# A change to a kernel

A Trainium2 kernel in Tile. Each change is traced through the code before it is run; then its result is given, and at the end why.

## The inputs

From the reference program:

~~~python
D_MODEL = 1024
BATCH = 1
SEQ = 512
DEPTH = 2
DEC_BATCH = 1
DEC_SEQ = 64
PAST_LEN = 512
CHUNK = 64
Q_BLOCK = 128
N_AB_LAYERS = (DEPTH + 1) // 2
N_SB_LAYERS = DEPTH // 2
N_SUB = 3
DN_HEADS = 8
DN_DK = 64
DN_DV = 64
DN_WIDTH = DN_HEADS * DN_DK
DN_CONV = 4
SC_WIDTH = D_MODEL // 2
SC_CONV = 3
AB_PROJ = 3 * DN_WIDTH + DN_HEADS * DN_DV + 2 * DN_HEADS + 3 * SC_WIDTH
AB_OUT = DN_HEADS * DN_DV + SC_WIDTH
SB_HEADS = 16
SB_DH = D_MODEL // SB_HEADS
SB_WIDTH = SB_HEADS * SB_DH
D_FF = 2816
NORM_EPS = 1e-6
kernel_name = 'hybrid_gdn_shortconv_stickbreak_stream_step'
~~~

The reference program's inputs, by name, type and shape:

~~~text
x_prompt: float32 [1, 512, 1024]
x_sample: float32 [1, 64, 1024]
c_prompt: float32 [1, 1024]
c_sample: float32 [1, 1024]
state_delta: float32 [1, 1, 8, 64, 64]
state_qkv_conv: float32 [1, 1, 3, 1536]
state_sconv: float32 [1, 1, 2, 512]
cache_k: float32 [1, 1, 16, 512, 64]
cache_v: float32 [1, 1, 16, 512, 64]
norm_g: float32 [2, 3, 1024]
ada_w: float32 [2, 1024, 9216]
ada_b: float32 [2, 9216]
ff_w_in: float32 [2, 2, 1024, 5632]
ff_w_out: float32 [2, 2, 2816, 1024]
ab_w_in: float32 [1, 1024, 3600]
ab_conv_qkv: float32 [1, 4, 1536]
dn_A_log: float32 [1, 8]
dn_dt_bias: float32 [1, 8]
dn_norm_g: float32 [1, 64]
sc_conv: float32 [1, 3, 512]
ab_w_out: float32 [1, 1024, 1024]
sb_w_qkv: float32 [1, 1024, 3072]
sb_w_out: float32 [1, 1024, 1024]
final_g: float32 [1024]
~~~

## The kernel

This version passes the check below. Parts that the changes do not touch are left out, as marked.

~~~python
from contextlib import ExitStack
import concourse.bass as bass
import concourse.tile as tile
from concourse import mybir
from concourse._compat import with_exitstack
import concourse._compat as _compat
def _warn_once_fixed(msg, *args, **kwargs):
    kwargs.pop("level", None)
    pass
_compat.warn_once_per_call_stack = _warn_once_fixed
_compat.log.warn_once_per_call_stack = _warn_once_fixed
try:
    import concourse.bass as _b
    _b.log.warn_once_per_call_stack = _warn_once_fixed
except Exception:
    pass
F32 = mybir.dt.float32
F32R = mybir.dt.float32r
BF = mybir.dt.bfloat16
I32 = mybir.dt.int32
AF = mybir.ActivationFunctionType
OP = mybir.AluOpType
AX = mybir.AxisListType
P = 128
NT = 576
NPR = 512
HALF = ((0, 288), (288, 576))
GROUPS = (((0, 288, 0),), ((288, 512, 0), (512, 576, 1)))
D = 1024
FF = 2816
CHUNKS = ((0, 8), (8, 8), (16, 6))
EPS = 1e-6
FIRST = "f0 00 f1 01 f2 s 02 f3 t 10 03 11 12 f4 13 04 14 f5 05 15 f6 06 16 f7 07 17"
RAW = 582
CV = 579
SOFF = 515
SEM = 200.0
SLACK = 500.0
LOV = ((),())
PK = ((1,5),(0,1))
LOLAG = 0
DSH = ((2, 4, 6), (1, 4, 6))
def plan():
    out = []
    def two(tiles):
        n = max(1, len(tiles) // 2)
        out.append([tiles[:n], tiles[n:]] if len(tiles) > 1 else [tiles])
    def ffn(f):
        for j0, nj in CHUNKS:
            for j in range(j0, j0 + nj):
                two([("in", f, tuple(range(8)), j * P), ("in", f, tuple(range(8)), FF + j * P)])
            ks = tuple(range(j0, j0 + nj))
            for ms in outs(nj):
                two([("out", f, ks, m * P) for m in ms])
    k8 = tuple(range(8))
    ffn(0)
    col = {"ab": "ab"}
    for i in range(4):
        col[f"q{i}"] = i * P
        col[f"k{i}"] = 512 + i * P
        col[f"v{i}"] = 1024 + i * P
        col[f"z{i}"] = 1536 + i * P
        col[f"B{i}"] = 2064 + i * P
        col[f"C{i}"] = 2576 + i * P
        col[f"x{i}"] = 3088 + i * P
    for pr in MIX0:
        two([("ab", 0, k8, col[n]) for n in pr])
    for ks in ABO:
        for ms in outs(len(ks)):
            two([("abo", 0, ks, m * P) for m in ms])
    ffn(1)
    ffn(2)
    for pr in MIX1:
        two([("sb", 0, k8, {"q": 0, "k": 1024, "v": 2048}[n[0]] + int(n[1:]) * P) for n in pr])
    for ks in SBO:
        for ms in outs(len(ks)):
            two([("sbo", 0, ks, m * P) for m in ms])
    ffn(3)
    return out
_m0 = ("ab k0 q0 v0 z0 C0 k1 x0 q1 v1 z1 z2 k2 q2 B0 C1 v2 x1 k3 C2 q3 v3 z3 x2 B1 C3 x3 B2 B3").split()
MIX0 = [tuple(_m0[i:i + 2]) for i in range(0, len(_m0), 2)]
_m1 = [f"{c}{i}" for i in range(8) for c in "qkv"]
MIX1 = [(_m1[i], _m1[i + 1]) for i in range(0, 24, 2)]
SBO = ((0, 1, 2, 3, 4), (5, 6, 7))
ABO = ((4, 5, 6, 7), (0, 1, 2, 3))
def blocks(gr):
    return sum(len(t[2]) for t in gr)
def outs(nk):
    n = 2 if nk > 4 else (4 if nk > 2 else 8)
    return [tuple(range(m, m + n)) for m in range(0, 8, n)]
class Model:
    def __init__(self):
        self.t = {"PE": 0.0, "DVE": 0.0, "ACT": 0.0, "POOL": 0.0, "SP": 0.0, "DMA": 0.0}
        self.w, self.r, self.base, self.ring = {}, {}, {}, {}
        self.table = None
    @staticmethod
    def region(ap):
        v = ap.ap
        if str(ap.space) == bass.MemoryType.DRAM:
            return 0, 1 << 40, 0, 1
        p, lo = divmod(ap.offset, v[0][0])
        return lo, lo + sum(abs(s) * (n - 1) for s, n in v[1:]) + 1, p, p + v[0][1]
    @staticmethod
    def size(ap):
        n = 1
        for _, c in ap.ap[1:]:
            n *= c
        return n
    def _end(self, table, ap, eng=None):
        lo, hi, p, q = self.region(ap)
        return max((e if eng is None else e + (130.0 if eng == f else SEM) for a, b, c, d, f, e in
                    table.get(ap.tensor.name, ()) if a < hi and lo < b and c < q and p < d), default=0.0)
    def ready(self, *aps):
        return max(self._end(self.w, ap) for ap in aps)
    def alloc(self, key, bufs, name):
        ring = self.ring.setdefault(key, [])
        if len(ring) >= bufs:
            old = ring.pop(0)
            ends = [row[-1] for t in (self.w, self.r) for row in t.pop(old, ())]
            self.base[name] = max(ends, default=0.0)
        ring.append(name)
    def free(self, key, bufs):
        ring = self.ring.get(key, [])
        if len(ring) < bufs:
            return 0.0
        return max((row[-1] for t in (self.w, self.r) for row in t.get(ring[0], ())), default=0.0)
    def issue(self, eng, outs, ins, cost):
        start = self.t[eng]
        for ap in ins:
            start = max(start, self._end(self.w, ap, eng))
            if str(ap.space) == bass.MemoryType.PSUM:
                ends = [row[-1] + SEM for row in self.r.get(ap.tensor.name, ()) if row[4] != eng]
                start = max([start] + ends)
        for ap in outs:
            start = max(start, self._end(self.w, ap), self._end(self.r, ap), self.base.get(ap.tensor.name, 0.0))
        end = start + cost
        self.t[eng] = end
        self.mark(outs, ins, end, eng)
        return end
    def mark(self, outs, ins, end, eng):
        for table, aps in ((self.w, outs), (self.r, ins)):
            for ap in aps:
                lo, hi, p, q = self.region(ap)
                rows = table.setdefault(ap.tensor.name, [])
                rows[:] = [x for x in rows if not (lo <= x[0] and x[1] <= hi and p <= x[2] and x[3] <= q)]
                rows.append((lo, hi, p, q, eng, end))
class Eng:
    def __init__(self, model, name, eng):
        self.m, self.name, self.eng = model, name, eng
    def __getattr__(self, op):
        real = getattr(self.eng, op)
        def call(*args, **kw):
            r = real(*args, **kw)
            aps = [x for x in args if hasattr(x, "tensor")]
            out = kw.get("out", aps[0])
            ins = aps[0 if "out" in kw else 1:] + [x for k, x in kw.items() if k not in ("out", "accum_out") and hasattr(x, "tensor")]
            outs = [out] + ([kw["accum_out"]] if "accum_out" in kw else [])
            if op == "activation" and args[2] not in (AF.Copy, AF.Identity, AF.Square, self.m.table):
                self.m.table = args[2]
                self.m.t["ACT"] += 1283.0
            self.m.issue(self.name, outs, ins, self.cost(op, out, ins))
            return r
        return call
    def cost(self, op, out, ins):
        n = Model.size(out)
        ps = any(str(x.space) == bass.MemoryType.PSUM for x in ins + [out])
        if self.name == "PE":
            if op == "transpose":
                return 107.0
            if ins[0].dtype == F32:
                return max(27.0, n * 1.667)
            return max(107.0, n * 0.417 + 3.0)
        if self.name == "ACT":
            return n * 0.833 + (51.0 if ps else 95.0)
        if self.name == "POOL":
            if op == "tensor_tensor" or op in ("tensor_mul", "tensor_add", "tensor_sub"):
                return n * 2.1 + 90.0
            return n * 1.0 + 90.0
        f = 130.0 if any(Model.size(x) == 1 for x in ins) and n > 1 else 65.0
        if op == "tensor_reduce":
            n = Model.size(ins[0])
        if op == "reciprocal":
            return n * 6.25 + 65.0
        if op in ("tensor_scalar", "tensor_copy", "memset") and not ps:
            return n * 0.52 + f
        return n * 1.04 + f
class Ring:
    def __init__(self, model, pool, bufs=1):
        self.m, self.pool, self.bufs = model, pool, bufs
    def tile(self, shape, dt, name, bufs=None):
        kw = {"bufs": bufs} if bufs else {}
        t = self.pool.tile(shape, dt, name=name, **kw)
        self.m.alloc((id(self), name), bufs or self.bufs, t.tensor.name)
        return t
    def free(self, name, bufs=None):
        return self.m.free((id(self), name), bufs or self.bufs)
class Sched:
    def __init__(self, model, room):
        self.m, self.room = model, room
        self.tasks = []
        self.running = False
    @property
    def clock(self):
        return self.m.t["PE"]
    def spawn(self, gen, at=0.0, low=False):
        t = [at, gen, False, low]
        self.tasks.append(t)
        self.tasks.sort(key=lambda v: v[3])
        return t
    def _step(self, t):
        self.running = True
        try:
            t[0] = next(t[1])
        except StopIteration:
            t[2] = True
            self.tasks.remove(t)
        self.running = False
    def tick(self):
        if self.running:
            return
        while True:
            due = [t for t in self.tasks if t[0] <= self.clock]
            if not due or self.room() > self.clock:
                return
            self._step(due[0])
    def finish(self, t):
        self.until(lambda: t[2])
    def until(self, done):
        while not done():
            u = min(self.tasks, key=lambda v: v[0])
            self.m.t["PE"] = max(self.clock, u[0], self.room())
            self._step(u)
@with_exitstack
def encoder_step(ctx: ExitStack, tc: tile.TileContext, a, o):
    nc = tc.nc
    M = Model()
# ... lines 237 to 243 left out
    base = Ring(M, ctx.enter_context(tc.tile_pool(name="base", bufs=1)), 1)
    wst = Ring(M, ctx.enter_context(tc.tile_pool(name="wst", bufs=3)), 3)
    wsp = Ring(M, ctx.enter_context(tc.tile_pool(name="wsp", bufs=4)), 4)
    psum = Ring(M, ctx.enter_context(tc.tile_pool(name="psum", bufs=4, space=bass.MemoryType.PSUM)), 4)
    S = Sched(M, lambda: psum.free("a"))
    dram = Ring(M, ctx.enter_context(tc.tile_pool(name="dram", bufs=2, space=bass.MemoryType.DRAM)), 2)
    ctx.enter_context(tc.manual_schedule())
    V, A, G, T = (Eng(M, n, e) for n, e in (("DVE", nc.vector), ("ACT", nc.scalar), ("POOL", nc.gpsimd),
                                            ("PE", nc.tensor)))
    def dma(out, in_, eng="SP"):
        (nc.sync if eng == "SP" else nc.scalar).dma_start(out, in_)
        outs, ins = ([x] if hasattr(x.tensor, "bufs") else [] for x in (out, in_))
        ap = (outs or ins)[0]
        start = M.issue(eng, outs, ins, 60.0)
        M.t["DMA"] = max(M.t["DMA"], start + 1300.0) + 4.0 * ap.ap[0][1] * Model.size(ap) / 300.0
        M.mark(outs, ins, M.t["DMA"] + 700.0, eng)
    NSM = a["small"].shape[1]
    x = base.tile([P, 8, NT], F32, name="x")
    small = base.tile([P, NSM], F32, name="small")
    cm = base.tile([P, 6, P], F32, name="cm")
    XH = base.tile([P, 8, NT], F32R, name="XH")
    XL = base.tile([P, 8, NT], F32R, name="XL")
    mod = base.tile([P, 2, 9, 8, 2], F32, name="mod")
    ones = base.tile([P, P], F32, name="ones")
# ... lines 268 to 288 left out
    def w_dma():
        if nxt[0] < len(grans):
            i, g = grans[nxt[0]]
            nxt[0] += 1
            n = blocks(pairs[i][g]) * P
            t = wst.tile([P, 1024], F32, name="stage")
            st[i, g] = t
            dma(t[:, :n], bass.AP(tensor=a["w"].tensor, offset=a["w"].offset + offs[i, g],
                                                ap=[[n, P], [1, n]]))
    def w_prep(i, g, E=None):
        if i >= len(pairs) or g >= len(pairs[i]):
            return
        h, l = wsp.tile([P, 1024], F32R, name="wh"), wsp.tile([P, 1024], F32R, name="wl")
        wt.setdefault(i, []).append((h, l))
        s = st.pop((i, g))
        n = blocks(pairs[i][g]) * P
        A.activation(h[:, :n], s[:, :n], AF.Copy)
        E = E or G if E or share[0] and M.t["POOL"] + 1.1 * n < M.t["DVE"] else V
        E.tensor_sub(l[:, :n], s[:, :n], h[:, :n].bitcast(F32))
        if not paused[0]:
            w_dma()
    pos = [0]
    def dense(evacs, ks=None, inter=False, mid=None):
# ... lines 312 to 315 left out
        for half, (t0, t1) in enumerate(HALF):
            if half == 1 and mid:
                mid()
            for q in range(n):
# ... lines 320 to 331 left out
                def mm(g, k):
# ... lines 333 to 337 left out
                    H, L = (XH, XL) if ks is None else SRC
                    if f:
                        ps[g] = psum.tile([P, 288], F32, name="d")
# ... lines 341 to 357 left out
    def dense_first(evacs, feed):
        pos[0] = 2
        ps = {}
        def mm(q, kt):
            for half, (t0, t1) in enumerate(HALF):
                for g in range(2):
                    wh, wl = wt[q][g]
                    c = kt * P
                    if (q, g, half) not in ps:
                        ps[q, g, half] = psum.tile([P, 288], F32, name="da"[q])
                    T.matmul(ps[q, g, half], wh[:, c:c + P], XH[:, kt, t0:t1], start=kt == 0, stop=False)
                    T.matmul(ps[q, g, half], wh[:, c:c + P], XL[:, kt, t0:t1], start=False, stop=False)
                    T.matmul(ps[q, g, half], wl[:, c:c + P], XH[:, kt, t0:t1], start=False, stop=kt == 7)
        for step in FIRST.split():
            if step[0] == "f":
                feed(int(step[1]))
# ... lines 374 to 389 left out
    SRC = [None, None]
    def rsqrt(v, y, t):
        V.tensor_scalar(y.bitcast(I32), v.bitcast(I32), -0.5, float(0x5F1FFFF9), op0=OP.mult, op1=OP.add)
        d = 3.17e-7
        for c1, c2 in ((0.703952253 * 2.38924456, -0.703952253), (1.5 * (1 + d), -0.5 * (1 + d))):
            V.tensor_mul(t, y, y)
            V.scalar_tensor_tensor(t, t, c2, v, op0=OP.mult, op1=OP.mult)
            V.scalar_tensor_tensor(y, t, c1, y, op0=OP.add, op1=OP.mult)
    acc = {}
    def stats(pool, m, half, E=G):
        t0, t1 = HALF[half]
        if m == 0:
            acc[half] = pool.tile([P, 288], F32, name=f"acc{half}")
            A.activation(acc[half], x[:, 0, t0:t1], AF.Square)
            return
        q = pool.tile([P, 288], F32, name="sq", bufs=2)
        A.activation(q, x[:, m, t0:t1], AF.Square)
        if m < 7:
            E.tensor_add(acc[half], acc[half], q)
        else:
            acc["last", half] = q
    def norm_r(pool, halves):
        n = 3 * len(halves)
        ps = psum.tile([P, 6], F32, name="a")[:96, :n]
        for j in range(n):
            half, js = halves[j // 3], slice(96 * (j % 3), 96 * (j % 3) + 96)
            T.matmul(ps[:, j:j + 1], acc[half][:, js], ones[:, 0:1], start=True, stop=False)
            T.matmul(ps[:, j:j + 1], acc["last", half][:, js], ones[:, 0:1], start=False, stop=True)
        v, t, r = (pool.tile([P, 6], F32, name=m, bufs=2)[:96, :n] for m in ("nv", "nt", "nr"))
        V.tensor_scalar(v, ps, 1.0 / D, EPS, op0=OP.mult, op1=OP.add)
        rsqrt(v, r, t)
        return r
    def spread(r):
        pb = psum.tile([P, 3, 96], F32, name="a")
        for j in range(3):
            T.matmul(pb[:, j], r[:, j:j + 1].to_broadcast([96, P]), ident[:96, :96], start=True, stop=True)
        return pb.rearrange("p j t -> p (j t)")
    def norm(pool, half, out):
        r = norm_r(pool, [half])
        yield M.ready(r)
        r = spread(r)
        late = []
        for kt in range(8):
            late.append(out(kt, half, r))
            if kt >= LOLAG:
                late.pop(0)()
            yield S.clock + 800.0
        for f in late:
            f()
    def modulated(pool, l, s, dsh=DSH):
        def out(kt, half, r):
            t0 = HALF[half][0]
            u = pool.tile([P, 288], F32, name="hf", bufs=5)
# ... lines 443 to 453 left out
            E = V if kt in LOV[half] else G
            return lambda: E.tensor_sub(XL[:, kt, t0:t0 + 288], u, XH[:, kt, t0:t0 + 288].bitcast(F32))
        return out
    def split(src, ks):
        for t0, t1 in HALF:
            for i in ks:
                A.activation(XH[:, i, t0:t1], src[:, i, t0:t1], AF.Copy)
                V.tensor_sub(XL[:, i, t0:t1], src[:, i, t0:t1], XH[:, i, t0:t1].bitcast(F32))
    def residual(l, s, m, half, ps):
        t0 = HALF[half][0]
        for c0, c1, g in GROUPS[half]:
            V.scalar_tensor_tensor(x[:, m, c0:c1], ps[:, c0 - t0:c1 - t0], mod[:, l, s * 3 + 2, m, g:g + 1],
                                   x[:, m, c0:c1], op0=OP.mult, op1=OP.add)
    aw = {}
    def ada_dma(pool, todo):
        if todo:
            l, n = todo.pop(0)
            aw[l, n] = pool.tile([P, D], F32, name="aw", bufs=3)
            dma(aw[l, n], a["ada"][l, n])
    def ada_tile(pool, cb, l, j, kt):
        w = aw.pop((l, j * 8 + kt))
        for g in range(2):
            jk = pool.tile([P, D], BF, name="jk")
            V.scalar_tensor_tensor(jk, w, 1.0, cb[:, g, :], op0=OP.mult, op1=OP.mult,
                                   accum_out=mod[:, l, j, kt, g:g + 1])
    def ada_end(l, j, k0=0, n=8):
        m = mod[:, l, j, k0:k0 + n]
        b = sm["ada_b"][:, l, j * 8 + k0:j * 8 + k0 + n].unsqueeze(2).to_broadcast([P, n, 2])
        V.tensor_add(m, m, b)
        s, kind = divmod(j, 3)
        if kind == 1:
            gn = sm["norm_g"][:, l * 3 + s, k0:k0 + n].unsqueeze(2).to_broadcast([P, n, 2])
            V.scalar_tensor_tensor(m, m, 1.0, gn, op0=OP.add, op1=OP.mult)
        if kind == 2 and s != 1:
            V.tensor_scalar(m, m, 0.5, None, op0=OP.mult)
# ... lines 489 to 502 left out
    def ada_cond(pool):
        cb = pool.tile([P, 2, D], F32, name="cb")
        dma(cb, bass.AP(tensor=a["c"].tensor, offset=a["c"].offset, ap=[[0, P], [D, 2], [1, D]]))
        A.activation(cb, cb, AF.Silu)
        return cb
    def last_pairs(pool, l, s, ks, out):
        task = {}
        def mk(ms):
            def evac(g, half, ps):
                residual(l, s, ms[g], half, ps)
                stats(pool, ms[g], half)
                if ms[g] == 7:
                    task[half] = S.spawn(norm_task(half))
            return evac
        def norm_task(half):
            yield M.ready(acc[half], acc["last", half])
            yield from norm(pool, half, out)
# ... lines 520 to 525 left out
    def start_sub(task, evacs):
        def mid():
            S.finish(task[1])
            hold[0] = False
        S.finish(task[0])
        dense(evacs, inter=True, mid=mid)
    def ffn(l, s, pool, task, out):
        for ci, (j0, nj) in enumerate(CHUNKS):
            HH = pool.tile([P, 8, NT], F32R, name="HH")
            HL = pool.tile([P, 8, NT], F32R, name="HL")
            for jj in range(nj):
                gate = {}
                def evac(g, half, ps, jj=jj, gate=gate):
                    t0, t1 = HALF[half]
                    if g == 0:
                        gate[half] = pool.tile([P, 288], F32, name="sg", bufs=2)
                        A.activation(gate[half], ps, AF.Silu)
                    else:
                        h = pool.tile([P, 288], F32, name="hm", bufs=2)
                        V.tensor_mul(h, gate[half], ps)
                        A.activation(HH[:, jj, t0:t1], h, AF.Copy)
                        V.tensor_sub(HL[:, jj, t0:t1], h, HH[:, jj, t0:t1].bitcast(F32))
                if ci == 0 and jj == 0:
                    ev0 = evac
                elif ci == 0 and jj == 1:
                    if callable(task):
                        dense_first([ev0, evac], task)
                    else:
                        start_sub(task, [ev0, evac])
                else:
                    dense(evac)
            SRC[0], SRC[1] = HH, HL
            ks = tuple(range(nj))
            if ci < 2:
                for ms in outs(nj):
                    dense(lambda g, half, ps: residual(l, s, ms[g], half, ps), ks=ks)
            else:
                return last_pairs(npool, l, s, ks, out)
    def mixer0(pool, task, npool):
        sy = pool.tile([P, 8, NT], F32, name="sy")
        gh = pool.tile([P, 5, 8], F32R, name="gh")
        gl = pool.tile([P, 5, 8], F32R, name="gl")
        LgtR = pool.tile([P, P], F32R, name="LgtR")
        LgbR = pool.tile([P, P], F32R, name="LgbR")
        A.activation(LgtR, Lgt, AF.Copy)
        A.activation(LgbR, Lgb, AF.Copy)
        EG = pool.tile([P, 3, 5, 8], F32, name="EG")
        B9 = pool.tile([P, 3, 4, 9], F32, name="B9")
        gs = pool.tile([P, 2, 4], F32, name="gs")
        cst = pool.tile([P, 12, 2, 3], F32, name="cst")
        sst = pool.tile([P, 4, 2, 2], F32, name="sst")
        prev = {}
        gdn_tasks = []
        def ab_task(ab):
            yield M.ready(ab[:64, 0:NT])
            pt = psum.tile([P, 5, 64], F32, name="a")
            for u in range(5):
                c = u * P
                if u < 4:
                    T.transpose(pt[:, u, :], ab[:64, c:c + P], ident[:64, :64])
                else:
                    for h in range(2):
                        T.matmul(pt[h * 64:h * 64 + 64, u, :], ab[:64, c:c + 64], ident[:64, :64], start=True, stop=True)
            tmp = t2k(P, 320).rearrange("p (i u h) -> p i u h", i=8, u=5)
            sa, beta, na, e, s1, p2, q, g = (tmp[:, i] for i in range(8))
# ... lines 591 to 596 left out
            xa = pool.tile([P, 8], F32, name="xa")
# ... lines 598 to 616 left out
            pg = psum.tile([P, 3, 5, 8], F32, name="a")
# ... lines 618 to 631 left out
        def raw_evac(i, raw, half, ps):
            if half == 0:
                G.memset(raw[:, 0:3], 0.0)
                G.tensor_copy(raw[:, 515:518], sm["sconv_qkv"][:, i])
                A.activation(raw[:, 3:291], ps, AF.Copy)
            else:
                A.activation(raw[:, 291:515], ps[:, 0:224], AF.Copy)
                A.activation(raw[:, 518:582], ps[:, 224:288], AF.Copy)
        def conv_task(c, i, raw, out):
            w = sm["w_qkv"][:, {"q": 0, "k": 4, "v": 8}[c] + i]
            for j in range(4):
                while M.t["DVE"] > S.clock + SLACK:
                    yield M.t["DVE"] - SLACK
                if j == 0:
                    V.tensor_scalar(out, raw[:, 0:CV], w[:, 0:1], None, op0=OP.mult)
                else:
                    V.scalar_tensor_tensor(out, raw[:, j:j + CV], w[:, j:j + 1], out, op0=OP.mult, op1=OP.add)
                yield S.clock
            yield M.ready(out)
            A.activation(out, out, AF.Silu)
        def raw_tile():
            S.until(lambda: sum(not t[2] for t in convs) < 3)
            return pool.tile([P, RAW], F32, name="raw", bufs=4)
        convs = []
        def conv(raw, out, w, taps, n):
            V.tensor_scalar(out, raw[:, 0:n], w[:, 0:1], None, op0=OP.mult)
            for j in range(1, taps):
                V.scalar_tensor_tensor(out, raw[:, j:j + n], w[:, j:j + 1], out, op0=OP.mult, op1=OP.add)
        KQ, VT, decay = {}, {}, {}
        lock = set()
        def take(k):
            while k in lock:
                yield S.clock + 300.0
            lock.add(k)
        xs = x.rearrange("p a b -> p (a b)")
        def own(p, name, shape, at):
            if p != 2:
                return pool.tile(shape, F32, name=name, bufs=2)
            n = shape[1] * (shape[2] if len(shape) > 2 else 1)
            v = xs[:, at:at + n]
            return v.rearrange("p (a b) -> p a b", b=shape[2]) if len(shape) > 2 else v
        def decay_task(p):
            while not prev["abt"][2] or p and p - 1 not in decay:
                yield S.clock + 300.0
            DM = {}
            rs2 = pool.tile([P, 2, 64], F32R, name="rs2")
# ... lines 678 to 682 left out
            pd = psum.tile([P, 64], F32, name="a")
            T.matmul(pd, LgbR, rs2[:, 0], start=True, stop=False)
            T.matmul(pd, LgbR, rs2[:, 1], start=False, stop=True)
            PS = pool.tile([P, P], F32, name="PS", bufs=3)
# ... lines 687 to 691 left out
            for h in range(2):
# ... lines 693 to 700 left out
                pd = psum.tile([P, 4, P], F32, name="a")
# ... lines 702 to 709 left out
        def t2k(parts, n, dt=F32):
            return pool.tile([P, NT], dt, name="t2k", bufs=3)[:parts, :n]
        def gdn_pair(p, kq, vt):
# ... lines 713 to 719 left out
            stok = pool.tile([P, 3, 64], F32, name="stok", bufs=3)
            nv = own(p, "nv", [P, 4, P], 2822)
            ssq = pool.tile([P, 18], F32, name="ssq")
            sq = t2k(P, 4 * P).rearrange("p (n t) -> p n t", t=P)
            pk = psum.tile([P, 4, P], F32, name="a")
# ... lines 725 to 730 left out
            pq = psum.tile([P, 4, P], F32, name="a")
# ... lines 732 to 736 left out
            pt = psum.tile([P, 3, 64], F32, name="a")
# ... lines 738 to 744 left out
            rs = pool.tile([P, 18], F32, name="rs", bufs=3)
            tt = pool.tile([P, 18], F32, name="tt")
            V.tensor_scalar(ssq, ssq, EPS, None, op0=OP.add)
            rsqrt(ssq, rs, tt)
            nrm = pool.tile([P, 9], F32, name="nrm")
            V.tensor_mul(nrm, ssq[:, 0:9], rs[:, 0:9])
            sc = pool.tile([P, 6, 9], F32, name="sc", bufs=3)
# ... lines 752 to 761 left out
            pv = psum.tile([P, 4, P], F32, name="a")
# ... lines 763 to 766 left out
            V.tensor_scalar(stok[:, 2], stok[:, 2], nrm[:, 8:9], None, op0=OP.mult)
            k3 = ktok.rearrange("p n (h d) -> p (n h) d", h=2)
            G.tensor_mul(k3, k3, c4[:, 0:8].unsqueeze(2).to_broadcast([P, 8, 64]))
            G.tensor_scalar(stok[:, 0], stok[:, 0], c4[:, 8:9], None, op0=OP.mult)
            nat = own(p, "nat", [P, 9, P], 1158)
            while p not in decay:
                yield S.clock + 500.0
            DM, PS = decay[p]
            for h in range(2):
                yield M.ready(DM[h])
                for n0 in (0, 2):
                    pk = psum.tile([P, 2, 2, P], F32, name="a")
# ... lines 779 to 791 left out
            pk = psum.tile([P, 2, 64], F32, name="a")
# ... lines 793 to 803 left out
        def each(f):
            for u in range(9):
                for r in r4:
                    f(u, r)
        def spill(src, dst):
            d = dram.tile([9, P, 32], F32, name="dz")
            rows, blk = d.rearrange("u p t -> p u t"), d.rearrange("u (b s) t -> (u b) s t", s=32)
            dma(rows if src.shape[0] == P else blk, src)
            dma(dst, rows if dst.shape[0] == P else blk)
        def inverse(nat):
            yield from take("solve")
            big = lambda n: pool.tile([P, 1024], F32, name="iz", bufs=2)[:n]
# ... lines 816 to 834 left out
            F, Ft = (pool.tile([P, 9, 32], F32, name=n) for n in ("iF", "iT"))
# ... lines 836 to 841 left out
            po = psum.tile([P, 9, 16], F32, name="a")
# ... lines 843 to 845 left out
            gt, g = (psum.tile([P, 9, 16], F32, name="a") for _ in range(2))
# ... lines 847 to 858 left out
            pa = psum.tile([P, 9, 32], F32, name="a")
# ... lines 860 to 866 left out
            pa = psum.tile([P, 9, 32], F32, name="a")
# ... lines 868 to 876 left out
            pa = psum.tile([P, 8, 64], F32, name="a")
# ... lines 878 to 882 left out
            pa = psum.tile([P, 8, 64], F32, name="a")
# ... lines 884 to 887 left out
        def gdn_chunks(p, ktok, stok, nv, sc, nat, DM, PS):
# ... lines 889 to 893 left out
            zst = pool.tile([P, 64], F32, name="zst")
            dma(zst, a["sdelta"][:, p])
            dst = pool.tile([P, 2, 64], F32, name="dst")
            yield M.ready(nat, zst)
            ot = pool.tile([P, 9, 64], F32, name="ot")
            u_s = pool.tile([P, 64], F32, name="us")
            x_s = pool.tile([P, 64], F32, name="xs")
            ps1 = psum.tile([P, 2, 64], F32, name="a")
            for r in hs:
                T.matmul(ps1[r, 0], kq[r, 0, SOFF:CV], zst[r], start=True, stop=True)
                T.matmul(ps1[r, 1], kq[r, 1, SOFF:CV], zst[r], start=True, stop=True)
            V.scalar_tensor_tensor(x_s, ps1[:, 0], neg[:, 8:9], stok[:, 2], op0=OP.mult, op1=OP.add)
            A.activation(ot[:, 8], ps1[:, 1], AF.Copy, scale=c6[:, 8:9])
            Sb = pool.tile([P, P], F32, name="Sb", bufs=2)
            for n in range(4):
                xr = pool.tile([P, 2, 64], F32, name="xr")
                cs = slice(n * P, (n + 1) * P)
                if n:
                    pa = psum.tile([P, 2, 64], F32, name="a")
                    T.matmul(pa, kq[:, 0, cs], Sb, start=True, stop=True)
                    for h in range(2):
                        ci = 2 * n + h
                        V.scalar_tensor_tensor(xr[:, h], pa[:, h], neg[:, ci:ci + 1], nv[:, n, h * 64:h * 64 + 64],
                                               op0=OP.mult, op1=OP.add)
                    pb = psum.tile([P, 2, 64], F32, name="a")
                    T.matmul(pb, kq[:, 1, cs], Sb, start=True, stop=True)
                    for h in range(2):
                        ci = 2 * n + h
                        A.activation(ot[:, ci], pb[:, h], AF.Copy, scale=c6[:, ci:ci + 1])
                    yield M.ready(xr)
                else:
                    yield M.ready(x_s)
                xv = xr if n else nv[:, 0].rearrange("p (h d) -> p h d", h=2)
                pu = psum.tile([P, 3, 64], F32, name="a")
                for h in range(2):
                    T.matmul(pu[:, h], nat[:, h * 4 + n], xv[:, h], start=True, stop=True)
                if n == 0:
                    T.matmul(pu[:, 2], nat[:, 8], x_s, start=True, stop=True)
                uu = pool.tile([P, 2, 64], F32, name="uu")
                for h in range(2):
                    ci = 2 * n + h
                    V.tensor_scalar(uu[:, h], pu[:, h], c3[:, ci:ci + 1], None, op0=OP.mult)
                if n == 0:
                    V.tensor_scalar(u_s, pu[:, 2], c3[:, 8:9], None, op0=OP.mult)
                yield M.ready(uu, u_s)
                pn = psum.tile([P, P], F32, name="a")
                T.matmul(pn, ktok[:, n], uu, start=True, stop=True)
                if n < 3:
                    Sn = pool.tile([P, P], F32, name="Sb", bufs=2)
                    G.memset(Sn[h0, h1], 0.0)
                    G.memset(Sn[h1, h0], 0.0)
                for h, r in enumerate(hs):
                    dst_ap = Sn[r, r] if n < 3 else dst[r, 0]
                    if n:
                        V.scalar_tensor_tensor(dst_ap, Sb[r, r], EG[r, 2, n, 2 * p + h:2 * p + h + 1], pn[r, r],
                                               op0=OP.mult, op1=OP.add)
                    else:
                        V.tensor_copy(dst_ap, pn[r, r])
                po = psum.tile([P, 3, 64], F32, name="a")
                for h in range(2):
                    T.matmul(po[:, h], DM[h][:, n], uu[:, h], start=True, stop=True)
                if n == 0:
                    T.matmul(po[:, 2], PS, u_s, start=True, stop=True)
                for h in range(2):
                    ci = 2 * n + h
                    if n:
                        V.scalar_tensor_tensor(ot[:, ci], po[:, h], c5[:, ci:ci + 1], ot[:, ci], op0=OP.mult, op1=OP.add)
                    else:
                        V.tensor_scalar(ot[:, ci], po[:, h], c5[:, ci:ci + 1], None, op0=OP.mult)
                if n == 0:
                    V.scalar_tensor_tensor(ot[:, 8], po[:, 2], c5[:, 8:9], ot[:, 8], op0=OP.mult, op1=OP.add)
                    pz = psum.tile([P, 64], F32, name="a")
                    for r in hs:
                        T.matmul(pz[r], stok[r, 0], u_s[r], start=True, stop=True)
                    for h, r in enumerate(hs):
                        V.scalar_tensor_tensor(dst[r, 1], zst[r], EG[r, 2, 4, 2 * p + h:2 * p + h + 1], pz[r],
                                               op0=OP.mult, op1=OP.add)
                if n < 3:
                    Sb = Sn
                yield M.ready(Sb) if n < 3 else S.clock
            dma(o["delta"][:, :, p], dst)
            so = t2k(P, 576).rearrange("p (n t) -> p n t", t=64)
            V.tensor_mul(so, ot, ot)
            vr = pool.tile([P, 9], F32, name="vr")
            V.tensor_reduce(vr, so, axis=AX.X, op=OP.add)
            V.tensor_scalar(vr, vr, 1.0 / 64.0, EPS, op0=OP.mult, op1=OP.add)
            ro = pool.tile([P, 9], F32, name="ro")
            rt = pool.tile([P, 9], F32, name="rt")
            rsqrt(vr, ro, rt)
            V.tensor_mul(ot, ot, ro.unsqueeze(2).to_broadcast([P, 9, 64]))
            while p not in zdone:
                yield S.clock + 2000.0
            yield M.ready(ot)
            pt = psum.tile([P, 4, P], F32, name="a")
            for n in range(4):
                T.transpose(pt[:, n, :], ot[:, 2 * n:2 * n + 2], ident)
            V.scalar_tensor_tensor(sy[:, p, 0:NPR], pt.rearrange("p n t -> p (n t)"), sm["dn_g"], sy[:, p, 0:NPR],
                                   op0=OP.mult, op1=OP.mult)
            pt = psum.tile([P, 64], F32, name="a")
            for r in hs:
                T.matmul(pt[r], ot[r, 8], ident[r, r], start=True, stop=True)
            lock.remove("chunk")
            V.scalar_tensor_tensor(sy[:, p, NPR:NT], pt, sm["dn_g"], sy[:, p, NPR:NT], op0=OP.mult, op1=OP.mult)
        zdone = set()
        raws, conv_in = {}, {}
        def evac_for(names):
            def evac(g, half, ps):
                nm = names[g]
                t0, t1 = HALF[half]
                c, i = nm[0], nm[1:]
                if nm == "ab":
                    if half == 0:
                        prev["ab"] = sy[:, 3]
                    A.activation(prev["ab"][:64, t0:t1], ps[:64], AF.Copy)
                    if half == 1:
                        prev["abt"] = S.spawn(ab_task(prev["ab"]))
                    return
                i = int(i)
                if c in "kqv":
                    if half == 0:
                        if c == "k":
                            if i == 3:
                                S.until(lambda: len(gdn_tasks) > 0 and gdn_tasks[0][2])
                            if i:
                                S.spawn(decay_task(i))
                            KQ[i] = own(i, "kq", [P, 2, CV], 0)
                        if c == "v":
                            VT[i] = raw_tile()[:, :CV]
                        raws[nm] = raw_tile()
                    ti = {"q": 0, "k": 4, "v": 8}[c] + i
                    raw_evac(ti, raws[nm], half, ps)
                    if half == 1:
                        raw = raws.pop(nm)
                        out = {"k": lambda: KQ[i][:, 0], "q": lambda: KQ[i][:, 1], "v": lambda: VT[i]}[c]()
                        G.tensor_copy(cst[:, ti, 0], raw[:, 512:515])
                        G.tensor_copy(cst[:, ti, 1], raw[:, 579:582])
                        convs.append(S.spawn(conv_task(c, i, raw, out), low=True))
                        if c == "v":
                            gdn_tasks.append(S.spawn(gdn_pair(i, KQ[i], VT[i])))
                elif c == "z":
                    A.activation(sy[:, i, t0:t1], ps, AF.Silu)
                    if half == 1:
                        zdone.add(i)
                elif c == "B":
                    if half == 0:
                        bt = raw_tile()[:, :NT]
                        conv_in["B", i] = bt
                    A.activation(conv_in["B", i][:, t0:t1], ps, AF.Copy)
                    if half == 1:
                        V.tensor_mul(sy[:, 4 + i], sy[:, 4 + i], conv_in["B", i])
                elif c == "C":
                    if half == 0:
                        conv_in["C"] = raw_tile()[:, :NT].rearrange("p (h t) -> p h t", h=2)
                    A.activation(conv_in["C"][:, half], ps, AF.Copy)
                elif c == "x":
                    if half == 0:
                        conv_in["x"] = raw_tile()
                        G.memset(conv_in["x"][:, 0:2], 0.0)
                        G.tensor_copy(conv_in["x"][:, 514:516], sm["sconv_sc"][:, i])
                        V.tensor_mul(conv_in["x"][:, 2:290], ps, conv_in["C"][:, 0])
                    else:
                        cx = conv_in["x"]
                        V.tensor_mul(cx[:, 290:514], ps[:, 0:224], conv_in["C"][:, 1, 0:224])
                        V.tensor_mul(cx[:, 516:580], ps[:, 224:288], conv_in["C"][:, 1, 224:288])
                        G.tensor_copy(sst[:, i, 0], cx[:, 512:514])
                        G.tensor_copy(sst[:, i, 1], cx[:, 578:580])
                        conv(cx, sy[:, 4 + i, 0:512], sm["w_sc"][:, i], 3, 512)
                        conv(cx[:, 514:580], sy[:, 4 + i, 512:576], sm["w_sc"][:, i], 3, 64)
            return evac
        for n, names in enumerate(MIX0):
            if n == 0:
                continue
            if n == 1:
                start_sub(task, [evac_for(MIX0[0]), evac_for(names)])
                share[0] = True
                xd = dram.tile([P, 8, NT], F32, name="xd")
                dma(xd, x)
            else:
                dense(evac_for(names))
        S.until(lambda: len(gdn_tasks) > 2 and gdn_tasks[2][2])
        dma(x, xd)
        split(sy, ABO[0])
        SRC[0], SRC[1] = XH, XL
        for ms in outs(4):
            dense(lambda g, half, ps: residual(0, 1, ms[g], half, ps), ks=ABO[0])
        S.until(lambda: len(gdn_tasks) > 3 and all(t[2] for t in gdn_tasks))
        split(sy, ABO[1])
        dma(o["qkvconv"], cst)
        dma(o["sconv"], sst)
        share[0] = False
        return last_pairs(npool, 0, 1, ABO[1], modulated(npool, 0, 2))
    def mixer1(pool, task, npool):
        so = pool.tile([P, 8, NT], F32, name="so")
        qbH = pool.tile([P, 9, P], F32R, name="qbH")
        qbL = pool.tile([P, 9, P], F32R, name="qbL")
        inv = pool.tile([P, 64], F32, name="inv")
        zf = pool.tile([P, 64], F32, name="zf")
        V.memset(zf, 0.0)
        for qb in (qbH, qbL):
            for h in range(2):
                r, c = slice(h * 64, h * 64 + 64), slice(64 - h * 64, 128 - h * 64)
                V.tensor_copy(qb[r, :, c], zf[r, None, :].to_broadcast([64, 9, 64]))
        visb = vis[:, 0:64]
        V.tensor_scalar(inv, visb, -1.0, 1.0, op0=OP.mult, op1=OP.add)
        att_tasks = []
        qkv = {}
        hs = (slice(0, 64), slice(64, 128))
        def att_pair(p, qf, kf, vf):
            while p and not att_tasks[p - 1][2]:
                yield S.clock + 300.0
            yield M.ready(qf, kf, vf)
            ck = pool.tile([P, NPR], F32, name="ck")
            dma(ck, a["ck"][p])
            vc = pool.tile([P, 4, P], F32, name="vc")
            dma(vc, a["cv"][p])
            dma(o["k"][p], kf)
            dma(o["v"][p], vf)
            kH = pool.tile([P, NT], F32R, name="kH")
            kL = pool.tile([P, NT], F32R, name="kL")
            cH = pool.tile([P, NPR], F32R, name="cH")
            cL = pool.tile([P, NPR], F32R, name="cL")
            A.activation(kH, kf, AF.Copy)
            V.tensor_sub(kL, kf, kH.bitcast(F32))
            for r in hs:
                dH = qbH[r, :, r]
                A.activation(dH, qf[r].rearrange("p (b t) -> p b t", t=64), AF.Copy)
                V.tensor_sub(qbL[r, :, r], qf[r].rearrange("p (b t) -> p b t", t=64), dH.bitcast(F32))
            vt = pool.tile([P, 5, P], F32, name="vtk")
            pt = psum.tile([P, 4, P], F32, name="a")
            for n in range(4):
                T.transpose(pt[:, n, :], vf[:, n * P:(n + 1) * P], ident)
            A.activation(vt[:, 0:4], pt, AF.Copy)
            pt = psum.tile([P, P], F32, name="a")
            T.transpose(pt[:64], vf[:, NPR:NT], ident)
            V.tensor_copy(vt[:64, 4], pt[:64])
            A.activation(cH, ck, AF.Copy)
            V.tensor_sub(cL, ck, cH.bitcast(F32))
            yield M.ready(cL)
            wts, sgs = {}, {}
            def scores(i):
                N = 64 * (i + 1) if i < 8 else NT
                sg = pool.tile([P, NT], F32, name="sg", bufs=2)
                sn = pool.tile([P, NT], F32, name="sn", bufs=2)
                parts = [(0, N, kH, kL, 0)] if i < 8 else [(0, NPR, cH, cL, 0), (NPR, NT, kH, kL, NPR)]
                for c0, c1, H, L, k0 in parts:
                    n = c1 - c0
                    ps = psum.tile([P, 512], F32, name="a")
                    for j, (q, k) in enumerate(((qbH, H), (qbH, L), (qbL, H))):
                        T.matmul(ps[:, :n], q[:, i], k[:, k0:k0 + n], start=j == 0, stop=j == 2)
                    A.activation(sg[:, c0:c1], ps[:, :n], AF.Sigmoid, scale=0.125)
                    A.activation(sn[:, c0:c1], ps[:, :n], AF.Sigmoid, scale=-0.125)
                G.tensor_mul(sg[:, N - 64:N], sg[:, N - 64:N], visb)
                G.tensor_mul(sn[:, N - 64:N], sn[:, N - 64:N], visb)
                G.tensor_add(sn[:, N - 64:N], sn[:, N - 64:N], inv)
                cp = pool.tile([P, NT + 1], F32, name="cp")
                V.memset(cp[:, N:N + 1], 1.0)
                rev = lambda t: bass.AP(tensor=t.tensor, offset=t.offset + N - 1, ap=[t.ap[0], [-1, N]])
                V.tensor_tensor_scan(rev(cp), rev(sn), ones[:, 0:1].to_broadcast([P, N]), 1.0, op0=OP.mult, op1=OP.mult)
                V.tensor_mul(sg[:, 0:N], sg[:, 0:N], cp[:, 1:N + 1])
                sgs[i] = sg
            def transp(i):
                sg = sgs.pop(i)
                N = 64 * (i + 1) if i < 8 else NT
                if i == 0:
                    wts[0] = pool.tile([P, 2, 2, 256], F32, name="wt0")
                if i == 4:
                    wts[1] = pool.tile([P, 4, 2, 256], F32, name="wt1")
                if i == 8:
                    wts[2] = pool.tile([P, 5, P], F32, name="wt2")
                nj = N // P
                pt = psum.tile([P, 4, P], F32, name="a")
                for j in range(nj):
                    T.transpose(pt[:, j, :], sg[:, j * P:(j + 1) * P], ident)
                if N % P:
                    pl = psum.tile([P, P], F32, name="a")
                    T.transpose(pl[:64], sg[:, nj * P:N], ident)
                if i < 8:
                    w = wts[i // 4]
                    qc = slice((i % 4) * 64, (i % 4) * 64 + 64)
                    if nj:
                        A.activation(w[:, 0:nj, :, qc], pt[:, 0:nj].rearrange("p j (h q) -> p j h q", h=2), AF.Copy)
                    if N % P:
                        G.memset(w[64:, nj, :, qc], 0.0)
                        V.tensor_copy(w[:64, nj, :, qc], pl[:64].rearrange("p (h q) -> p h q", h=2))
                else:
                    w = wts[2]
                    A.activation(w[:, 0:4], pt, AF.Copy)
                    V.tensor_copy(w[:64, 4], pl[:64])
            def pv(gi):
                po = psum.tile([P, 256], F32, name="a")
                w = wts.pop(gi)
                if gi < 2:
                    nj = 2 * gi + 2
                    for j in range(nj):
                        q0 = 128 if j == nj - 1 else 0
                        for h, r in enumerate(hs):
                            T.matmul(po[r, q0:], vt[:, j, r], w[:, j, h, q0:], start=j == 0, stop=j == nj - 1)
                    A.activation(so[:, p, gi * 256:gi * 256 + 256], po, AF.Copy)
                else:
                    for j in range(5):
                        for h, r in enumerate(hs):
                            if j < 4:
                                T.matmul(po[r, 0:64], vc[:, j, r], w[:, j, r], start=j == 0, stop=False)
                            else:
                                T.matmul(po[r, 0:64], vt[:64, 4, r], w[:64, 4, r], start=False, stop=True)
                    A.activation(so[:, p, NPR:NT], po[:, 0:64], AF.Copy)
            scores(0)
            yield M.ready(sgs[0])
            for i in range(9):
                if i < 8:
                    scores(i + 1)
                    yield M.ready(sgs[i])
                transp(i)
# ... lines 1207 to 1211 left out
        def evac_for(names):
            def evac(g, half, ps):
                nm = names[g]
                t0, t1 = HALF[half]
                c, i = nm[0], int(nm[1:])
                if half == 0:
                    if i > 2:
                        S.finish(att_tasks[i - 3])
                    qkv[nm] = pool.tile([P, NT], F32, name=c + "f", bufs=3)
                A.activation(qkv[nm][:, t0:t1], ps, AF.Copy)
                if c == "v" and half == 1:
                    att_tasks.append(S.spawn(att_pair(i, qkv.pop(f"q{i}"), qkv.pop(f"k{i}"), qkv.pop(f"v{i}"))))
# ... lines 1224 to 1232 left out
        for gi, ks in enumerate(SBO):
            S.finish(att_tasks[ks[-1]])
            split(so, ks)
            if gi < len(SBO) - 1:
                for ms in outs(len(ks)):
# ... lines 1238 to 1240 left out
    npool = Ring(M, ctx.enter_context(tc.tile_pool(name="npool", bufs=1)), 1)
    yo = {}
    def final(kt, half, r):
        t0, t1 = HALF[half]
        y = yo["y"]
        V.scalar_tensor_tensor(y[:, kt, t0:t1], x[:, kt, t0:t1], sm["final_g"][:, kt:kt + 1], r, op0=OP.mult, op1=OP.mult)
        if kt % 2:
            dma(o["y"][:, kt - 1:kt + 1, t0:t1], y[:, kt - 1:kt + 1, t0:t1])
        return lambda: None
    task = {}
    with tc.tile_pool(name="ada", bufs=1) as ap, tc.tile_pool(name="ffn", bufs=1) as fp:
        ap, fp = Ring(M, ap), Ring(M, fp)
        crow = [ap.tile([P, D], F32, name="awp", bufs=3)[0:1] for _ in range(2)]
# ... lines 1254 to 1259 left out
        for n in ("HH", "HL"):
            v = fp.tile([P, 8, NT], F32R, name=n).rearrange("p a b -> p (a b)")
            aws += [v[:, k * D:(k + 1) * D].bitcast(F32) for k in range(4)]
        def ada_load(kt):
            if kt < 8:
                aw[0, kt] = ap.tile([P, D], F32, name="aw", bufs=3)
                dma(aw[0, kt], a["ada"][0, kt])
        def shift(kt):
            ada_tile(ap, cb, 0, 0, kt)
            m = mod[:, 0, 0, kt]
            V.tensor_scalar(m, m, sm["ada_b"][:, 0, kt:kt + 1], None, op0=OP.add)
            ada_load(kt + 3)
# ... lines 1272 to 1279 left out
        cT = ap.tile([P, 8, 2], F32, name="cT")
        A.activation(cT, sm["cT"], AF.Silu)
        cb = ap.tile([P, 2, D], F32, name="cb")
        row = ap.tile([P, D], F32, name="awp", bufs=3)[:, :P]
        G.memset(row, 0.0)
        pbs = {}
        for g in range(2):
            for h in range(2):
                pbs[g, h] = psum.tile([P, 512], F32, name="a")
# ... lines 1289 to 1297 left out
        def scales(n):
            bank[:] = [psum.tile([P, 136], F32, name="a")]
            pr = bank[0][:, 0:128]
            for k in range(8):
                for i in range(4):
                    c = k % 2 * 512 + i * P
                    T.matmul(pr[32 * i:32 * i + 2], cT[:, k], aws[4 * n + k // 2][:, c:c + P], start=k == 0, stop=k == 7)
        def scales_out():
            pr, pc = bank[0][:, 0:128], bank[0][:, 128:136]
            for i in range(4):
                q = slice(32 * i, 32 * i + 2)
                A.activation(row[q], pr[q], AF.Copy)
            T.matmul(pc, row, sel, start=True, stop=True)
        def scales_end(n):
            V.tensor_copy(mod[:, 0, 1, 4 * n:4 * n + 4], bank[0][:, 128:136].rearrange("p (i g) -> p i g", g=2))
            ada_end(0, 1, 4 * n, 4)
# ... lines 1314 to 1322 left out
        for half in range(2):
            pb = spread(rr[:, 3 * half:3 * half + 3])
            r[half] = npool.tile([P, 288], F32, name=f"acc{half}")
# ... lines 1326 to 1329 left out
        def feed(kt):
            for half in range(2):
                out0(kt, half, r[half])()
            if kt in (1, 2):
                w_prep(1, kt - 1, G)
            if kt < 7:
                shift(kt + 1)
            if kt == 4:
                paused[0] = False
                for _ in range(2):
                    w_dma()
                dma(cm[:, 1:], a["cm"][:, 1:])
# ... lines 1342 to 1346 left out
    with tc.tile_pool(name="m0", bufs=1) as mp:
        mp = Ring(M, mp)
        task = mixer0(mp, task, npool)
    with tc.tile_pool(name="ada", bufs=1) as ap, tc.tile_pool(name="ffn", bufs=1) as fp:
# ... lines 1351 to 1356 left out
    with tc.tile_pool(name="m1", bufs=1) as mp:
        mp = Ring(M, mp)
        task = mixer1(mp, task, npool)
    with tc.tile_pool(name="ffn", bufs=1) as fp:
        fp = Ring(M, fp)
        yo["y"] = fp.tile([P, 8, NT], F32, name="yf")
# ... lines 1363 to 1365 left out
SMALL = [("ada_b", (2, 72)), ("norm_g", (6, 8)), ("final_g", (8,)), ("w_qkv", (12, 4)), ("w_sc", (4, 3)),
         ("dn_g", (1,)), ("dt_bias", (8,)), ("A_log", (8,)), ("sconv_qkv", (12, 3)), ("sconv_sc", (4, 2)), ("cT", (8, 2)), ("low", (1,))]
def kernel(**inputs):
# ... lines 1369 to 1376 left out
    for f in range(4):
        src["in", f] = a["ff_w_in"][f // 2, f % 2]
        src["out", f] = a["ff_w_out"][f // 2, f % 2]
    src["ab", 0] = a["ab_w_in"][0]
    src["abo", 0] = a["ab_w_out"][0]
    src["sb", 0] = a["sb_w_qkv"][0]
# ... lines 1383 to 1387 left out
    for pr in plan():
        for gr in pr:
            tiles = []
            for s, f, ks, c in gr:
                w = wab if c == "ab" else src[s, f][:, c:c + P]
                w = w[ks[0] * P:(ks[-1] + 1) * P]
                tiles.append(w.reshape(len(ks), P, P).transpose(1, 0, 2))
# ... lines 1395 to 1399 left out
    bc = lambda v: _np.tile(v.reshape(1, -1), (P, 1))
# ... lines 1401 to 1432 left out
    ia = {k: nc.dram_tensor(f"in_{k}", v.shape, _mybir.dt.from_np(v.dtype), kind="ExternalInput").ap()
          for k, v in arrays.items()}
    oa = {k: nc.dram_tensor(f"out_{k}", s, _mybir.dt.float32, kind="ExternalOutput").ap() for k, s in outs.items()}
# ... lines 1436 to 1452 left out
~~~

## The check

Each version is built for the chip and then run in the instruction-level simulator with its race detector on. The run must end, and the outputs must be finite and agree with the reference within bounds. A version can fail by a data race, a semaphore race, a deadlock, NaN or inf, wrong values, a read of memory that it has not written, or a refusal by the build. The simulator fills memory that was never written with NaN and refuses most reads of bytes that still belong to an earlier tile. Tile gives a tile its slot at its first write; tiles of one tag take their slots in the order in which the code first writes them, while other ready work may be reordered; a deadlock over slots is found when the kernel is built.

## Change 1, to the kernel above

~~~diff
--- before.py
+++ after.py
@@ -77,7 +77,7 @@
             two([("sbo", 0, ks, m * P) for m in ms])
     ffn(3)
     return out
-_m0 = ("ab k0 q0 v0 z0 C0 k1 x0 q1 v1 z1 z2 k2 q2 B0 C1 v2 x1 k3 C2 q3 v3 z3 x2 B1 C3 x3 B2 B3").split()
+_m0 = ("ab k0 q0 v0 z0 C0 k1 x0 q1 v1 z1 z2 k2 q2 B0 C1 v2 k3 x1 C2 q3 v3 x2 C3 B1 B2 x3 B3 z3").split()
 MIX0 = [tuple(_m0[i:i + 2]) for i in range(0, len(_m0), 2)]
 _m1 = [f"{c}{i}" for i in range(8) for c in "qkv"]
 MIX1 = [(_m1[i], _m1[i + 1]) for i in range(0, 24, 2)]
@@ -1043,18 +1043,18 @@
                         V.tensor_mul(sy[:, 4 + i], sy[:, 4 + i], conv_in["B", i])
                 elif c == "C":
                     if half == 0:
-                        conv_in["C"] = raw_tile()[:, :NT].rearrange("p (h t) -> p h t", h=2)
-                    A.activation(conv_in["C"][:, half], ps, AF.Copy)
+                        conv_in["C", i] = raw_tile()[:, :NT].rearrange("p (h t) -> p h t", h=2)
+                    A.activation(conv_in["C", i][:, half], ps, AF.Copy)
                 elif c == "x":
                     if half == 0:
                         conv_in["x"] = raw_tile()
                         G.memset(conv_in["x"][:, 0:2], 0.0)
                         G.tensor_copy(conv_in["x"][:, 514:516], sm["sconv_sc"][:, i])
-                        V.tensor_mul(conv_in["x"][:, 2:290], ps, conv_in["C"][:, 0])
+                        V.tensor_mul(conv_in["x"][:, 2:290], ps, conv_in["C", i][:, 0])
                     else:
                         cx = conv_in["x"]
-                        V.tensor_mul(cx[:, 290:514], ps[:, 0:224], conv_in["C"][:, 1, 0:224])
-                        V.tensor_mul(cx[:, 516:580], ps[:, 224:288], conv_in["C"][:, 1, 224:288])
+                        V.tensor_mul(cx[:, 290:514], ps[:, 0:224], conv_in["C", i][:, 1, 0:224])
+                        V.tensor_mul(cx[:, 516:580], ps[:, 224:288], conv_in["C", i][:, 1, 224:288])
                         G.tensor_copy(sst[:, i, 0], cx[:, 512:514])
                         G.tensor_copy(sst[:, i, 1], cx[:, 578:580])
                         conv(cx, sy[:, 4 + i, 0:512], sm["w_sc"][:, i], 3, 512)
~~~

### Trace

1. The hunks.
- Hunk 1: the tail of `_m0` is reordered, so `MIX0` pairs change from the ninth pair on. This touches weight order in `plan()`, the allocation order of tag `raw` (`bufs=4`), `KQ[3]`, `zdone`, and `sy[:, 3]`, `sy[:, 5:8]`.
- Hunk 2: `conv_in["C"]` becomes `conv_in["C", i]`, at one allocation, one write and three reads.

2. Pairs. Both lists hold 29 names. Old tail: (v2,x1) (k3,C2) (q3,v3) (z3,x2) (B1,C3) (x3,B2) (B3). New tail: (v2,k3) (x1,C2) (q3,v3) (x2,C3) (B1,B2) (x3,B3) (z3). The set of names is the same. `plan()` and `mixer0` both iterate `MIX0`, so weight columns follow the names. The singleton `z3` has column 1536+384 = 1920, width 128, inside the z range.

3. Order inside `dense`. The printed lines have `for half` outermost, so a pair (A,B) is evacuated as A half 0, B half 0, A half 1, B half 1. The body of `dense` is partly left out.

4. Does x read the right C? In (x1,C2): x1 h0 reads `["C",1][:,0]`, C2 h0 makes a new tile, and x1 h1 reads `["C",1][:,1]`. With the old single key, x1 h1 would have read C2. The index closes that, and the same holds for (x2,C3). C1, C2 and C3 are complete one or two pairs before their x. The key `conv_in["x"]` stays unindexed, and no pair holds two x names.

5. Does B multiply a finished conv? `V.tensor_mul(sy[:, 4 + i], sy[:, 4 + i], conv_in["B", i])` needs the conv of x_i.
- B1 and B2 follow x1 and x2 by whole pairs.
- In (x3,B3), x3 h1 writes `sy[:, 7]` 0:512 and 512:576, and B3 h1 is traced after it. The read sees written bytes.

6. `z3` last. `gdn_chunks(3)` holds `while p not in zdone` until z3 h1. `mixer0` runs every `dense` of `MIX0` before `S.until(... all(t[2] for t in gdn_tasks))`, so the wait is met. No earlier `until` asks for task 3. `sy[:, 3]` also holds `ab`, whose transposes are traced at the start, long before z3 overwrites it.

7. `k3` moved into v2's pair. At h0 it runs `S.until(gdn_tasks[0][2])`, which needs `zdone` 0, set in pair 3. It spawns `decay_task(3)`, which waits for `decay[2]`, spawned at k2. `PS` has `bufs=3`, and the fourth PS reuses the slot of pair 0, finished by then. `kq` has `bufs=2`: `own(2, ...)` is a view of x, so KQ3 also takes the slot of pair 0.

8. Trace-time gate in `raw_tile`: it needs fewer than 3 unfinished convs. The `conv_task` generators wait only on model clocks, so `until` always steps them to the end.

9. Allocation order of `raw` from pair 7, with calls in trace order:
- (k2,q2): rk2, rq2.
- (B0,C1): B0, C1.
- (v2,k3): VT2, rv2, rk3.
- (x1,C2): x1, C2.
- (q3,v3): rq3, VT3, rv3.
- Then x2, C3, B1, B2, x3, B3.

A VT tile is first written by its conv at half 1 or later, and it is held until the `gdn_pair` reads it. Those reads, at lines 738 to 744 and 763 to 766, are left out.

10. Live count in (v2,k3), four slots.
- At h0: C1 is held until x1, rv2 and rk3 are written. That makes three, with rk2, rq2 and B0 freeable by earlier DVE work.
- After h1 the v conv first writes VT2, the fourth slot. It fits.

11. The next pair, x1 h0: `G.memset(conv_in["x"][:, 0:2], 0.0)` needs a fifth slot. C1 cannot be freed, because x1 reads it. A slot comes only from rv2 or rk3, through conv instructions on DVE, or from VT2, after the `gdn_pair` reads it.
- `raw_tile()` forces progress only while 3 or more convs are unfinished. Only the v2 and k3 convs need be pending, so nothing is forced.
- The convs are `low=True` and yield while `M.t["DVE"] > S.clock + SLACK`. The DVE is also loaded by the GDN tasks and weight splits.
- If x1's first write precedes VT2's, x1 takes the fourth slot. C2 h0 then needs rv2 or rk3. The k3 conv writes to `kq` and needs no raw slot, so it can free rk3.

12. Is there a cycle? The kernel runs under `tc.manual_schedule()`, which by its name keeps traced order per engine.
- rk3 and rv2 are released only after the last tap, with the Silu on `out` after that.
- Suppose all four slots are held (C1, rv2, rk3, VT2) and remaining taps are traced after x1's `V.tensor_mul`. That multiply waits for a slot that only later DVE instructions free.
- Suppose instead VT2 is unwritten and C2's `A.activation` is traced first. Then ACT waits for the k3 conv, and the v conv, spawned first, waits on DVE for a slot ahead of it.
- In the passing order only rv2, VT2, x1 and C1 meet here, which is exactly four. The new order adds rk3, making five, unless a conv is fully traced within one half-group of matmuls.

13. Remaining places. (q3,v3) holds C2, rq3, rv3 and VT3 while VT2 may still be live. (x2,C3) then needs two more. (B1,B2) with C3 needs three, and x3 with B3 and C3 needs three.

14. Weighing. The values, key indices and task waits all close. The open risk is the five tiles C1, rv2, VT2, rk3, x1 against `bufs=4`, repeated at (x2,C3) with C2, VT3 and rv3. Whether it bites depends on model timing and on left-out lines. The convs are low priority and the gate of 3 forces nothing here, so a slot deadlock found at build is the most likely first failure.

Verdict before the run: it deadlocks (chance of passing: 42 in 100).

### Result

The version passed the check.

## Why change 1 passed

A near version read memory that it had not written, or went out of bounds:

~~~text
RuntimeError: Attempt to read data for sbuf tensor raw_7486 (id: 794) accessed memory that's potentially conflicting with
  - raw_6910 (line 192, id: 751)
~~~

From that version to this one:

~~~diff
--- before.py
+++ after.py
@@ -1044,6 +1044,6 @@
                 elif c == "C":
                     if half == 0:
-                        conv_in["C"] = raw_tile()[:, :NT].rearrange("p (h t) -> p h t", h=2)
-                    A.activation(conv_in["C"][:, half], ps, AF.Copy)
+                        conv_in["C", i] = raw_tile()[:, :NT].rearrange("p (h t) -> p h t", h=2)
+                    A.activation(conv_in["C", i][:, half], ps, AF.Copy)
                 elif c == "x":
                     if half == 0:
@@ -1051,9 +1051,9 @@
                         G.memset(conv_in["x"][:, 0:2], 0.0)
                         G.tensor_copy(conv_in["x"][:, 514:516], sm["sconv_sc"][:, i])
-                        V.tensor_mul(conv_in["x"][:, 2:290], ps, conv_in["C"][:, 0])
+                        V.tensor_mul(conv_in["x"][:, 2:290], ps, conv_in["C", i][:, 0])
                     else:
                         cx = conv_in["x"]
-                        V.tensor_mul(cx[:, 290:514], ps[:, 0:224], conv_in["C"][:, 1, 0:224])
-                        V.tensor_mul(cx[:, 516:580], ps[:, 224:288], conv_in["C"][:, 1, 224:288])
+                        V.tensor_mul(cx[:, 290:514], ps[:, 0:224], conv_in["C", i][:, 1, 0:224])
+                        V.tensor_mul(cx[:, 516:580], ps[:, 224:288], conv_in["C", i][:, 1, 224:288])
                         G.tensor_copy(sst[:, i, 0], cx[:, 512:514])
                         G.tensor_copy(sst[:, i, 1], cx[:, 578:580])
~~~

The key `conv_in["C", i]` is what holds. The new order pairs (x1,C2) and (x2,C3), and `for half` is the outer loop of `dense`, so the evacuations run x1 half 0, C2 half 0, x1 half 1, C2 half 1.

With one key, C2 half 0 rebinds `conv_in["C"]` to a fresh `raw_tile()` and writes only `[:, 0]`. Then x1 half 1 reads `conv_in["C"][:, 1, 0:224]`, which is C2's unwritten half. The check refuses most reads of bytes that still belong to an earlier tile. That fits the near message on `raw_7486` and `raw_6910`: likely C2 and the earlier owner of its slot. The indexed reads take C1, finished two pairs earlier. In the passing kernel the single key was safe because no C_{i+1} began before x_i ended.

The other risk is `raw` with `bufs=4`: C1, VT2, x1 and the conv inputs of v2 and k3 meet. The two conv inputs are released by `conv_task` taps. The k3 taps write `KQ[3]` and need no `raw` slot. The v2 taps have two matmul groups before x1's first write, if `dense`, whose body is partly left out, runs its groups one after another. The build found no slot deadlock. Whether trace timing cleared it is not shown. On the chip this is not run.

The trace in hindsight. Step 12 went wrong.

It demanded a conv traced "within one half-group of matmuls". If `dense` runs its groups in turn, two groups (k3 half 1, x1 half 0) lie between v2's spawn and x1's memset. By `cost`, at three matmuls per k as in `dense_first`, that is 2 × 24 × 123 ≈ 5900 ns, against 431 + 3 × 732 ≈ 2630 ns of taps, other DVE load aside.

Steps 13 and 14 missed that the passing order already brings C2, VT3, x2 and the q3 and v3 conv inputs together; only z3's group stood before x2.

Step 4 found the real guard, but C1, C2 and C3 each lead their x by two pairs, not "one or two"; only C0 leads by one.

To carry over. When reordered names put a producer of index i+1 in the same pair as a consumer of index i, check every dictionary key that is rebound at half 0 and read at half 1. Before forecasting a slot deadlock from a count of live tiles, check whether the instructions that free a slot need one themselves or are traced behind the write that waits.
